# A change to a kernel

A Trainium2 kernel in Tile. Each change is traced through the code before it is run; then its result is given, and at the end why.

## The inputs

From the reference program:

~~~python
D_MODEL = 2048
BATCH = 1
SEQ = 256
DEPTH = 2
MLSTM_HEADS = 4
MLSTM_V_DIM = D_MODEL // (2 * MLSTM_HEADS)
MLSTM_QK_DIM = MLSTM_V_DIM // 2
MLSTM_CHUNK = 64
CONV_WIDTH = 4
HEAD_DIM = 64
ATTN_HEADS = D_MODEL // (2 * HEAD_DIM)
KV_HEADS = 4
WINDOW = 128
ATTN_BLOCK = WINDOW
D_FF = 4 * D_MODEL
NORM_EPS = 1e-6
N_MOD = 6
MLSTM_QK_W = MLSTM_HEADS * MLSTM_QK_DIM
MLSTM_V_W = MLSTM_HEADS * MLSTM_V_DIM
ATTN_Q_W = ATTN_HEADS * HEAD_DIM
ATTN_KV_W = KV_HEADS * HEAD_DIM
D_MIX = MLSTM_V_W + ATTN_Q_W
IN_SIZES = (MLSTM_QK_W, MLSTM_QK_W, MLSTM_V_W, MLSTM_V_W, MLSTM_HEADS, MLSTM_HEADS, ATTN_Q_W, ATTN_KV_W, ATTN_KV_W)
D_IN = sum(IN_SIZES)
kernel_name = 'hymba_mlstm_swa_sink_alibi_sandwich_adaln'
_drawn_inputs = setup_inputs
def setup_inputs(seed: int = 0) -> dict:
    key = jax.random.key(seed)
    ks = jax.random.split(key, 24)
    nrm = jax.random.normal
    L = DEPTH
    def gain(k, shape):
        return 1.0 + 0.05 * nrm(k, shape, jnp.float32)
    return {
        'x': nrm(ks[0], (BATCH, SEQ, D_MODEL), jnp.float32),
        'c': nrm(ks[1], (BATCH, D_MODEL), jnp.float32),
        'w_ada': 0.5 * D_MODEL ** -0.5 * nrm(ks[2], (L, D_MODEL, N_MOD * D_MODEL), jnp.float32),
        'b_ada': 0.02 * nrm(ks[3], (L, N_MOD * D_MODEL), jnp.float32),
        'g_pre_mix': gain(ks[4], (L, D_MODEL)),
        'g_post_mix': gain(ks[5], (L, D_MODEL)),
        'g_pre_mlp': gain(ks[6], (L, D_MODEL)),
        'g_post_mlp': gain(ks[7], (L, D_MODEL)),
        'w_in': D_MODEL ** -0.5 * nrm(ks[8], (L, D_MODEL, D_IN), jnp.float32),
        'conv_w': CONV_WIDTH ** -0.5 * nrm(ks[9], (L, CONV_WIDTH, 2 * MLSTM_QK_W), jnp.float32),
        'conv_b': 0.02 * nrm(ks[10], (L, 2 * MLSTM_QK_W), jnp.float32),
        'b_i': 0.1 * nrm(ks[11], (L, MLSTM_HEADS), jnp.float32),
        'b_f': jnp.linspace(3.0, 6.0, MLSTM_HEADS, dtype=jnp.float32)[None, :] + 0.1 * nrm(ks[12], (L, MLSTM_HEADS), jnp.float32),
        'g_mlstm_head': gain(ks[13], (L, MLSTM_HEADS, MLSTM_V_DIM)),
        'g_attn_out': gain(ks[14], (L, ATTN_Q_W)),
        'attn_sinks': 0.5 * nrm(ks[15], (L, ATTN_HEADS), jnp.float32),
        'w_out': D_MIX ** -0.5 * nrm(ks[16], (L, D_MIX, D_MODEL), jnp.float32),
        'w_up': D_MODEL ** -0.5 * nrm(ks[17], (L, D_MODEL, D_FF), jnp.float32),
        'w_down': D_FF ** -0.5 * nrm(ks[18], (L, D_FF, D_MODEL), jnp.float32),
    }
def setup_inputs(seed=0):
    import zlib
    import numpy as np
    out = dict(_drawn_inputs(seed))
    spreads = {}
    factors = {'g_post_mlp': 2.854,
     'conv_b': 8.0,
     'b_i': 64.0,
     'g_mlstm_head': 21.615,
     'g_attn_out': 11.638,
     'g_post_mix': 2.751,
     'attn_sinks': 3.57}
    for name, (base, spread) in spreads.items():
        noise = np.random.default_rng([zlib.crc32(name.encode()), seed]).standard_normal(out[name].shape)
        drawn = base * np.exp(spread * noise) if base else spread * noise
        out[name] = jnp.asarray(drawn.astype(out[name].dtype))
    for name, factor in factors.items():
        out[name] = (out[name] * factor).astype(out[name].dtype)
    return out
~~~

## The kernel

This version passes the check below. Parts that the changes do not touch are left out, as marked.

~~~python
from contextlib import ExitStack, nullcontext
import concourse.bass as bass
import concourse.tile as tile
from concourse import mybir
from concourse._compat import with_exitstack
F32 = mybir.dt.float32
F32R = mybir.dt.float32r
BF16 = mybir.dt.bfloat16
I32 = mybir.dt.int32
AF = mybir.ActivationFunctionType
ALU = mybir.AluOpType
AX = mybir.AxisListType
PSUM = bass.MemoryType.PSUM
P = 128
D = 2048
KT = D // P
S = 256
DEPTH = 2
EPS = 1e-6
NH = 4
DK = 128
DV = 256
BIG = 1e30
NL = 234
O_GPM, O_GPL, O_CW, O_CB, O_GM, O_GA, O_SK, O_BI = 0, 16, 32, 64, 72, 80, 88, 104
O_BA, O_GQM, O_GQL = 106, 202, 218
NCOL = DEPTH * NL
K_ID, K_DIST, K_CAUS = 0, 128, 512
NCONST = 640
@with_exitstack
def hymba_kernel(ctx: ExitStack, tc: tile.TileContext, x_d, c_d, cols_d, cons_d, wada_d,
                 wst_d, wsu_d, win_d, wg_d, wout_d, wup_d, wdn_d, out_d):
    nc = tc.nc
    G = nc.gpsimd
    strict = {"on": False, "last": {}}
    class Engine:
        def __init__(self, engine):
            self.engine = engine
# ... lines 39 to 43 left out
            def pinned(*args, **kw):
                if not strict["on"]:
                    with tc.issue_after(last):
                        return make(*args, **kw)
                made = tc.keep_in_program_order(make(*args, **kw))
                strict["last"][self] = made.ins
                return made
            return pinned
    V, A, T = Engine(nc.vector), Engine(nc.scalar), Engine(nc.tensor)
    def pool(name, bufs=1, **kw):
        return ctx.enter_context(tc.tile_pool(name=name, bufs=bufs, **kw))
# ... lines 55 to 63 left out
    smp = pool("small", bufs=4)
# ... lines 65 to 68 left out
    x = xp.tile([P, 2, D], F32, name="x")
    cols = cp.tile([P, NCOL], F32, name="cols")
    cons = cp.tile([P, NCONST], F32, name="cons")
    cact = cp.tile([P, D], F32, name="cact")
    zrow = cp.tile([4, P], F32, name="zrow")
    orow = cp.tile([4, P], F32, name="orow")
# ... lines 75 to 77 left out
    eps = cp.tile([P, 1], F32, name="eps")
# ... lines 79 to 81 left out
    YW = 2 * (DV + 1)
    CH = [slice(c * 512, (c + 1) * 512) for c in range(4)]
    TK = [slice(0, P), slice(P, S)]
    def ytile(name):
        return yp.tile([P, YW], F32, tag="y", name=name)[:, 0:512]
    def both_parts(name):
        return htp.tile([P, 4, 2, S], F32R, tag="ht", name=name)
    def square_sum(src, acc, name, **kw):
        jk = jkp.tile([P, 512], BF16, tag="jk", name=name)
        return A.activation(jk[:, :src.shape[-1]], src, AF.Square, accum_out=acc, **kw).ins
    def lcol(l, off, n):
        base = l * NL + off
        return cols[:, base:base + n]
    hold = {"hi": None, "lo": None, "ada": None}
    def rsqrt(ssq, n_over, n, name):
        v, y, t = [smp.tile([P, n], F32, tag=f"rs_{a}", name=f"{name}_{a}") for a in "vyt"]
        V.tensor_scalar(v, ssq, 1.0 / n_over, EPS, ALU.mult, ALU.add)
        V.tensor_scalar(y.bitcast(I32), v.bitcast(I32), -0.5, 1597463007.0, ALU.mult, ALU.add)
        V.tensor_scalar(v, v, -0.5, None, ALU.mult)
        for _ in range(3):
            V.tensor_tensor(t, y, y, ALU.mult)
            V.tensor_tensor(t, t, v, ALU.mult)
            last = V.scalar_tensor_tensor(y, t, 1.5, y, ALU.add, ALU.mult)
        hold["ada"] = last.ins
        return y
    def rsqrt_one(ssq, n_over, name):
        h, y, t = [smp.tile([P, 1], F32, tag=f"rs_{a}", name=f"{name}_{a}") for a in "vyt"]
        A.activation(y, ssq, AF.Sqrt, bias=eps, scale=1.0 / n_over)
        V.tensor_scalar(h, ssq, -0.5 / n_over, -0.5 * EPS, ALU.mult, ALU.add)
        V.reciprocal(y, y)
        V.tensor_scalar(t, y, y, h, ALU.mult, ALU.mult)
        V.scalar_tensor_tensor(y, t, 1.5, y, ALU.add, ALU.mult)
        return y
    SHA, SCA, GTA, SHM, SCM, GTM = range(6)
    plan = []
    def halves(kind, l, u, src):
        return [("w", [((kind, l, u), 8 * i)], src[i]) for i in range(2)]
    def ada_items(l, vs, j0=0, j1=KT // 2):
        return [("a", l, v, jp) for jp in range(j0, j1) for v in vs]
    def weave(ws, *segments):
        at = {}
        for ads, start, upto in segments:
            for k, a in enumerate(ads):
                at.setdefault(start + int(k * (upto - start) / len(ads)), []).append(a)
        for n, w in enumerate(ws):
            plan.append(w)
            plan.extend(at.pop(n, []))
        assert not at
    UV0, UKV, UQ0, UQ1, UQM, UKM, UV1, UO0, UO1 = range(9)
    FIRST = (UV0, UKV, UQ0, UQ1)
    NUP = (4, 2)
    LAST = (0, 1, 2, 3)
# ... lines 134 to 174 left out
    LA, RING, AHEAD = 2, 4, 5
    raws, splits, elsewhere = {}, {}, {}
    st = {"load": 0, "split": 0, "mm": 0, "ahead": LA + 1}
    modc = [colp.tile([P, 6, KT], F32, name=f"modc{l}") for l in range(DEPTH)]
    modn = {}
    def load_to(n):
        while st["load"] <= min(n, len(loads) - 1):
            k = st["load"]
            raw = rawp.tile([P, 2048], F32, tag="raw", name=f"raw{k}")
            nc.sync.dma_start(raw, loads[k])
            raws[k] = raw
            st["load"] += 1
    def behind(what):
        return tc.issue_after(hold[what]) if hold[what] is not None else nullcontext()
# ... lines 189 to 206 left out
    def ada_until(l, *vs, n=KT):
        while any(modn.get((l, v), 0) < n for v in vs):
            ada_op()
    def split_hi():
        s = st["split"]
        n, unit, kt, k0 = subs[s]
        while ada_fifo and ada_fifo[0][0] < n - 3:
            ada_op()
        load_to(n + AHEAD)
        raw = raws[n][:, k0 * 512:(k0 + 2) * 512].rearrange("p (a b) -> p a b", a=2)
        if s in elsewhere:
            hi, lo = elsewhere.pop(s)()
        else:
            hi = hip.tile([P, 2, 512], F32R, tag="whi", name=f"whi{s}")
            lo = lop.tile([P, 2, 512], F32R, tag="wlo", name=f"wlo{s}")
        with behind("hi"):
            A.activation(hi, raw, AF.Copy)
        splits[s] = (unit, kt, hi, lo, raw)
    def split_lo():
        s = st["split"]
        n = subs[s][0]
        unit, kt, hi, lo, raw = splits[s]
        if ada_fifo and ada_fifo[0][0] < n:
            ada_op()
        with behind("lo"):
            V.tensor_tensor(lo, raw, hi.bitcast(F32), ALU.subtract)
        splits[s] = (unit, kt, hi, lo)
        st["split"] += 1
    def split():
        split_hi()
        split_lo()
    def split_to(n):
        while st["split"] < min(n, len(subs)):
            split()
    def prefill(n=LA):
        split_to(st["mm"] + n)
    def take():
        s = st["mm"]
        st["mm"] += 1
        return splits.pop(s)
    class Task:
        def __init__(self, gen):
            self.gen, self.done = gen, False
            tasks.append(self)
        def advance(self):
            try:
                next(self.gen)
            except StopIteration:
                self.done = True
                tasks.remove(self)
        def finish(self):
            n = 0
            while not self.done:
                n += 1
                assert n < 500
                self.advance()
                if n > 3:
                    side()
    tasks = []
    live = {"x": 0, "w": 0, "t": 0, "q": 0}
    def side():
        for t in list(tasks):
            if not t.done:
                t.advance()
    def xalloc(name):
        live["x"] += 1
        assert live["x"] <= 4, name
        return ps_x.tile([P, 512], F32, tag="x", name=name)
    def xdone(n=1):
        live["x"] -= n
    class Unit:
        def __init__(self, name, unit, nk, act, body, spare=False, banks=2):
            self.unit, self.nk, self.act, self.body, self.spare = unit, nk, act, body, spare
            self.started = [False] * banks
            if spare:
                self.ps = [xalloc(f"{name}_{b}") for b in range(banks)]
            else:
                self.ps = [ps_mm.tile([P, 512], F32, tag="mm", name=f"{name}_{b}") for b in range(banks)]
        def mm(self, slab, **kw):
            unit, kt0, hi, lo = slab
            assert unit == self.unit, (unit, self.unit)
            for k in range(2):
                xh, xl = self.act(kt0 + k)
                self.body(self, xh, xl, hi[:, k, :], lo[:, k, :], kt0 + k, **kw)
        def slabs(self, n):
            for _ in range(n):
                prefill(st["ahead"])
                side()
                self.mm(take())
        def slabs_by_token(self):
            prefill(RING)
            four = [take() for _ in range(4)]
            for tok in range(2):
                for s in four:
                    if tok == 0:
                        side()
                    self.mm(s, toks=(tok,))
        def run(self, deep=0):
            self.slabs(self.nk // 2 - deep)
            for _ in range(deep):
                st["ahead"] += 1
                self.slabs(1)
            st["ahead"] = LA + 1
            return self.ps
        def products(self, o, b, pairs, kt):
            last = kt == self.nk - 1
            for i, (a, w) in enumerate(pairs):
                T.matmul(o, a, w, start=not self.started[b], stop=last and i == 2, skip_group_check=True)
                self.started[b] = True
    def body_xs(u, xh, xl, wh, wl, kt, toks=(0, 1)):
        for tok in toks:
            h, l_ = xh[:, TK[tok]], xl[:, TK[tok]]
            pairs = ((h, wh), (l_, wh), (h, wl)) if len(toks) > 1 else ((h, wh), (h, wl), (l_, wh))
            u.products(u.ps[tok], tok, pairs, kt)
    def body_ws(u, xh, xl, wh, wl, kt):
        for j in range(4):
            cs = slice(j * P, (j + 1) * P)
            u.products(u.ps[j // 2][:, (j % 2) * S:(j % 2) * S + S], j // 2,
                       ((wh[:, cs], xh), (wh[:, cs], xl), (wl[:, cs], xh)), kt)
    ONES = [(j, w) for j in range(4) for w in (1, 0)]
    TWOS = [(j + k, w) for j in (0, 2) for w in (1, 0) for k in range(2)]
    def body_wide(u, xh, xl, wh, wl, kt):
        for j, wide in ONES if kt % 8 else TWOS:
            cs = slice(j * P, (j + 1) * P)
            if wide:
                T.matmul(u.ps[j], wh[:, cs], u.act.both(kt), start=kt == 0, stop=False, skip_group_check=True)
            else:
                T.matmul(u.ps[j][:, 0:S], wl[:, cs], xh, start=False, stop=kt == u.nk - 1, skip_group_check=True)
    def body_mix(u, xh, xl, wh, wl, kt):
        for j in range(2):
            cs = slice(j * P, (j + 1) * P)
            u.products(u.ps[0][:, j * S:j * S + S], 0, ((wh[:, cs], xh), (wh[:, cs], xl), (wl[:, cs], xh)), kt)
        for tok in range(2):
            h, l_ = xh[:, TK[tok]], xl[:, TK[tok]]
            u.products(u.ps[1][:, tok * S:tok * S + S], 1,
                       ((h, wh[:, 256:512]), (l_, wh[:, 256:512]), (h, wl[:, 256:512])), kt)
    def pair(b):
        return b.rearrange("p (j t) -> p j t", j=2)
    gps = {}
    def gate_rows(l, v):
        while modn.get((l, v), 0) < KT or live["x"] > 3:
            yield
        ps = xalloc(f"psg{l}_{v}")
        T.transpose(ps[0:KT, 0:P], modc[l][:, v, :], ident)
        row = smp.tile([P, 4, P], F32, tag="hf", bufs=2, name=f"grow{l}_{v}")[0:KT, 0, :]
        V.tensor_copy(row, ps[0:KT, 0:P])
        xdone()
        dr = drp.tile([KT, P], F32, tag="gdr", name=f"gdr{l}_{v}")
        nc.sync.dma_start(dr, row)
        gp = gpp.tile([P, D], F32, tag="gp", name=f"gp{l}_{v}")
        nc.sync.dma_start(gp, dr.rearrange("a b -> (a b)").partition_broadcast(P))
        gps[l, v] = gp
    class PreNorm:
        def __init__(self, tag, l, vsc, vsh, yg=None, ssy=None):
            self.tag, self.l, self.vsc, self.vsh, self.yg, self.ssy = tag, l, vsc, vsh, yg, ssy
            self.xn, self.groups, self.r, self.sums = {}, {}, {}, {}
        def gain(self, tok):
            tot = smp.tile([P, 1], F32, tag="ssq1", name=f"sst{self.tag}_{tok}")
            V.tensor_reduce(tot, self.ssy[:, tok, :], AX.X, ALU.add)
            return rsqrt_one(tot, D, f"rp{self.tag}_{tok}")
        def sums_of(self, tok):
            if tok not in self.sums:
                self.sums[tok] = smp.tile([P, 3, 4], F32, tag="sums", name=f"sums{self.tag}_{tok}")
            return self.sums[tok]
        def old(self, tok, c):
            square_sum(x[:, tok, CH[c]], self.sums_of(tok)[:, 0, c:c + 1], f"jkx{self.tag}_{tok}_{c}")
        def branch(self, tok, c, waste):
            q, y = self.sums_of(tok), self.yg[c][tok]
            V.scalar_tensor_tensor(waste, y, 2.0, x[:, tok, CH[c]], ALU.mult, ALU.mult, accum_out=q[:, 1, c:c + 1])
            square_sum(y, q[:, 2, c:c + 1], f"jkb{self.tag}_{tok}_{c}")
        def step(self, c, tok, r, store=False):
            xc = x[:, tok, CH[c]]
            V.scalar_tensor_tensor(xc, self.yg[c][tok], r, xc, ALU.mult, ALU.add)
            if store:
                nc.sync.dma_start(out_d[tok, :, CH[c]], xc)
        def squares(self, tok):
            return smp.tile([P, 4], F32, tag="ssq4", name=f"sq{self.tag}_{tok}")
        def root(self, tok, sq):
            ssq = smp.tile([P, 1], F32, tag="ssq1", name=f"ssq{self.tag}_{tok}")
            V.tensor_reduce(ssq, sq, AX.X, ALU.add)
            self.r[tok] = rsqrt_one(ssq, D, f"rn{self.tag}_{tok}")
        def root_after(self, tok, r):
            q = smp.tile([P, 3], F32, tag="sums3", name=f"sum3{self.tag}_{tok}")
            v = smp.tile([P, 1], F32, tag="ssq1", name=f"ssq{self.tag}_{tok}")
            V.tensor_reduce(q, self.sums[tok], AX.X, ALU.add)
            V.tensor_scalar(v, q[:, 2:3], r, q[:, 1:2], ALU.mult, ALU.add)
            V.scalar_tensor_tensor(v, v, r, q[:, 0:1], ALU.mult, ALU.add)
            V.tensor_scalar(v, v, 0.0, 1.0 / D, ALU.max, ALU.mult)
            self.r[tok] = rsqrt_one(v, 1, f"rn{self.tag}_{tok}")
        def scale(self, tok, chunks, by=(1, 3)):
            for c in chunks:
                o = self.xn[c, tok] = ytile(f"xn{self.tag}_{c}_{tok}")
                if c in by:
                    A.activation(o, x[:, tok, CH[c]], AF.Copy, scale=self.r[tok])
                else:
                    V.tensor_scalar(o, x[:, tok, CH[c]], self.r[tok], None, ALU.mult)
        def norm(self, tok):
            sq = self.squares(tok)
            for c in range(4):
                square_sum(x[:, tok, CH[c]], sq[:, c:c + 1], f"jk{self.tag}_{tok}_{c}")
            self.root(tok, sq)
            self.scale(tok, range(4))
        def group(self, g, tok):
            hh, hl, mods, hf = self.begin(g, tok)
            ps = xalloc(f"pst{self.tag}_{g}_{tok}")
            for k in range(4):
                T.transpose(ps[:, k * P:(k + 1) * P], self.xn[g, tok][:, k * P:(k + 1) * P], ident)
            def scaled(ks):
                for k in ks:
                    A.activation(hf[:, k, :], ps[:, k * P:(k + 1) * P], AF.Identity, bias=mods[k][1], scale=mods[k][0])
                if 3 in ks:
                    xdone()
            return (lambda: scaled((0, 1)), lambda: scaled((2, 3)), lambda: A.activation(hh, hf, AF.Copy),
                    lambda: V.tensor_tensor(hl, hf, hh.bitcast(F32), ALU.subtract))
        def whole_group(self, g, tok):
            for f in self.group(g, tok):
                f()
        def group_fast(self, g, tok, between):
            hh, hl, mods, hf = self.begin(g, tok)
            ps = [xalloc(f"pst{self.tag}_{g}_{tok}_{i}") for i in range(2)]
            pk = [ps[k // 2][:, (k % 2) * P:(k % 2 + 1) * P] for k in range(4)]
            for k in range(4):
                T.transpose(pk[k], self.xn[g, tok][:, k * P:(k + 1) * P], ident)
            for k, (gc, sc) in enumerate(mods):
                A.activation(hh[:, k, :], pk[k], AF.Identity, bias=sc, scale=gc)
            between()
            for i in range(2):
                kk = slice(2 * i, 2 * i + 2)
                for k in range(2 * i, 2 * i + 2):
                    V.tensor_scalar(hf[:, k, :], pk[k], mods[k][0], mods[k][1], ALU.mult, ALU.add)
                V.tensor_tensor(hl[:, kk, :], hf[:, kk, :], hh[:, kk, :].bitcast(F32), ALU.subtract)
            xdone(2)
        def begin(self, g, tok):
            tag, l = self.tag, self.l
            ada_until(l, self.vsc, self.vsh, n=4 * g + 4)
            if g not in self.groups:
                self.groups[g] = both_parts(f"ht{tag}_{g}")
            hh, hl = [self.groups[g][:, :, a, TK[tok]] for a in range(2)]
            mods = [[modc[l][:, v, kt:kt + 1] for v in (self.vsc, self.vsh)] for kt in range(4 * g, 4 * g + 4)]
            return hh, hl, mods, smp.tile([P, 4, P], F32, tag="hf", bufs=2, name=f"hf{tag}_{g}_{tok}")
        def turn_in(self, xnT, tok, g0=0):
            for g in range(g0, 4):
                ps = xalloc(f"pst{self.tag}_{g}_{tok}")
                for k in range(4):
                    T.transpose(ps[:, k * P:(k + 1) * P], self.xn[g, tok][:, k * P:(k + 1) * P], ident)
                o = xnT[g][:, :, TK[tok]]
                p4 = ps.rearrange("p (k t) -> p k t", k=4)
                if g % 2:
                    A.activation(o, p4, AF.Copy)
                else:
                    V.tensor_copy(o, p4)
                xdone()
        def modulate(self, e, xnT, hfp):
            tag, l, g = self.tag, self.l, e // 2
            ada_until(l, self.vsc, self.vsh, n=2 * e + 2)
            if g not in self.groups:
                self.groups[g] = both_parts(f"ht{tag}_{g}")
            hh, hl = [self.groups[g][:, 2 * (e % 2):2 * (e % 2) + 2, a, :] for a in range(2)]
            hf = hfp.tile([P, 2, S], F32, tag="r", name=f"hfs{tag}_{e}")
            for k in range(2):
                kt = 2 * e + k
                src = xnT[g][:, kt % 4, :]
                gc, sc = [modc[l][:, v, kt:kt + 1] for v in (self.vsc, self.vsh)]
                if k % 2:
                    A.activation(hf[:, k, :], src, AF.Identity, bias=sc, scale=gc)
                else:
                    V.tensor_scalar(hf[:, k, :], src, gc, sc, ALU.mult, ALU.add)
            A.activation(hh, hf, AF.Copy)
            V.tensor_tensor(hl, hf, hh.bitcast(F32), ALU.subtract)
        def __call__(self, kt):
            t = self.groups[kt // 4][:, kt % 4]
            return t[:, 0, :], t[:, 1, :]
        def both(self, kt):
            return self.groups[kt // 4][:, kt % 4].rearrange("p a t -> p (a t)")
    def in_ht(t):
        v = t.rearrange("p (a k) b s -> p a k (b s)", a=2)
        return v[:, 0], v[:, 1]
    def in_s(tiles):
        return [t.rearrange("p (k b) s -> p k (b s)", k=2) for t in tiles]
    def spread(s0, places, later):
        for i, t in enumerate(places):
            elsewhere[s0 + 1 + i] = lambda t=t: t
        for i, f in enumerate(later):
            elsewhere[s0 + 8 + i] = f
    def turn(units, evac, early, nrm, make, staged=None):
        s0 = st["mm"]
        units[0].slabs(1)
        split_to(s0 + 7)
        rest = []
        for i, u in enumerate(units[1:]):
            if early is not None and i == 3:
                early(0)
            side()
            rest.append((u, take()))
            u.mm(rest[-1][1], toks=(0,))
            split_to(s0 + 8 + (early is not None))
        strict["on"] = True
        for u, slab in rest[:6]:
            u.mm(slab, toks=(1,))
        ahead = st["split"] > s0 + 8
        evac(0)
        r = nrm.gain(0)
        if not ahead:
            split_hi()
        nrm.root_after(0, r)
        nrm.step(0, 0, r)
        nrm.scale(0, (0,), ())
        nrm.step(1, 0, r)
        nrm.scale(0, (1,), ())
        steps = nrm.group(0, 0)
        units[-1].mm(rest[6][1], toks=(1,))
        for f in steps[:3]:
            f()
        nrm.step(2, 0, r)
        if not ahead:
            split_lo()
        split_hi()
        if early is not None:
            early(1)
        steps[3]()
        nrm.step(3, 0, r)
        split_lo()
        evac(1)
        steps = nrm.group(1, 0)
        unit = make[0]()
        four = [take() for _ in range(2)]
        for slab in four:
            unit.mm(slab, toks=(0,))
        r = nrm.gain(1)
        steps[0]()
        nrm.root_after(1, r)
        steps[1]()
        steps[2]()
        nrm.step(0, 1, r)
        nrm.scale(1, (0,), ())
        nrm.step(1, 1, r)
        nrm.scale(1, (1,), ())
        split_hi()
        steps[3]()
        def between():
            split_lo()
            nrm.step(2, 1, r)
        nrm.group_fast(0, 1, between)
        four.append(take())
        unit.mm(four[2], toks=(0,))
        steps = nrm.group(1, 1)
        unit.mm(four[0], toks=(1,))
        unit.mm(four[1], toks=(1,))
        split_hi()
        for f in steps:
            f()
        split_lo()
        nrm.step(3, 1, r)
        four.append(take())
        unit.mm(four[3], toks=(0,))
        for slab in four[2:]:
            unit.mm(slab, toks=(1,))
        units = [unit]
        strict["on"] = False
        hold["hi"], hold["lo"], hold["ada"] = [strict["last"][e] for e in (A, V, V)]
        for tok in range(2):
            nrm.scale(tok, range(2, 4))
        if staged:
            order, wide, small, done = staged
            xnT = {g: wide.tile([P, 4, S], F32, tag="sl", name=f"xnT{nrm.tag}_{g}") for g in (2, 3)}
            for tok in range(2):
                nrm.turn_in(xnT, tok, 2)
            strict["last"].clear()
            for m in make[1:]:
                units.append(m())
                units[-1].slabs(4)
            for e in range(4, 8):
                nrm.modulate(e, xnT, small)
                for u in order:
                    units[u].slabs(1)
                    if e == 7 and u < 3:
                        done(u, units[u])
            return units
        for g in (2, 3):
            for tok in range(2):
                nrm.whole_group(g, tok)
        strict["last"].clear()
        for m in make[1:]:
            units.append(m())
            units[-1].slabs(4)
        return units
    crow = gpp.tile([P, D], F32, tag="gp", name="crow")[0:1, :]
    nc.sync.dma_start(crow, c_d)
    nc.sync.dma_start(cols, cols_d)
    nc.sync.dma_start(cons, cons_d)
    for tok in range(2):
        nc.sync.dma_start(x[:, tok, :], x_d[tok])
    for c in range(4):
        ps = xalloc(f"psc{c}")
        T.matmul(ps, orow[0:1, :], crow[:, CH[c]], start=True, stop=True)
        sg = ytile(f"sgc{c}")
        A.activation(sg, ps, AF.Sigmoid)
        V.tensor_tensor(cact[:, CH[c]], ps, sg, ALU.mult)
        xdone()
    hT = PreNorm("a0", 0, SCA, SHA)
    starts = []
    for l in range(DEPTH):
        L = str(l)
        def unit(u, body, nm, spare=False):
            return Unit(f"{nm}{L}", ("in", l, u), KT, hT, body, spare)
        if l == 0:
            with tc.tile_pool(name="start", bufs=1) as stp, tc.tile_pool(name="start2", bufs=2) as stp2:
                xnT = [stp.tile([P, 4, S], F32, name=f"xnT{g}") for g in range(4)]
# ... lines 615 to 617 left out
                first = [unit(UV0, body_xs, "vm0"), unit(UKV, body_mix, "kva"),
                         unit(UQ0, body_ws, "qa0", True), unit(UQ1, body_ws, "qa1", True)]
                for e in range(8):
                    hT.modulate(e, xnT, stp2)
# ... lines 622 to 625 left out
        qkp = mix.enter_context(tc.tile_pool(name="qk" + L, bufs=3))
        vp = mix.enter_context(tc.tile_pool(name="v" + L, bufs=1))
        tp = mix.enter_context(tc.tile_pool(name="tmp" + L, bufs=2))
        fl = {}
        def walloc(name, count=1):
            live["w"] += count
            assert live["w"] <= 7, name
            return tp.tile([P, 384], F32, tag="w", bufs=7, name=name)
        def talloc(name):
            live["t"] += 1
            assert live["t"] <= 3, name
            return tp.tile([P, 2, S], F32, tag="t2k", bufs=3, name=name)
        ha = {}
        kaT = vp.tile([P, 2, S], F32, name=f"kaT{L}")
        vat = vp.tile([P, 2, S], F32, name=f"vat{L}")
        ssa = smp.tile([P, 2, 4], F32, tag="ssa", name=f"ssa{L}")
        mx, nm, sm, es = [vp.tile([P, 16, 2], F32, name=f"{n}{L}") for n in ("mx", "nm", "sm", "es")]
        sk = lcol(l, O_SK, 16)
        def evac_kv(ps):
            A.activation(kaT, pair(ps[0]), AF.Copy)
            A.activation(vat, pair(ps[1]), AF.Copy)
            fl["kv"] = True
            yield
        def evac_qa(un, u):
            live["q"] += 1
            qa = qkp.tile([P, 4, S], F32, tag="qk", name=f"qa{L}_{u}")
            for b in range(2):
                A.activation(qa[:, 2 * b:2 * b + 2, :], pair(un.ps[b]), AF.Copy, scale=0.125)
            if un.spare:
                xdone(2)
            fl["qa", u] = qa
            yield
        def by_group(t, u, i):
            return t.rearrange("p (u a i b) c -> p u i a b c", u=2, a=2, i=2, b=2)[:, u, i]
        def swa_pair(h, po):
            u, j, heads = h // 8, h % 4, (h, h + 4)
            live["w"] += 2
            pss = [xalloc(f"pss{L}_{g}") for g in heads]
            for c0, c1, tok, keys in ((0, P, 0, TK[0]), (P, 3 * P, 1, slice(0, S))):
                for a in range(2):
                    rows = slice(64 * a, 64 * a + 64)
                    T.matmul(pss[a][:, c0:c1], fl["qa", u][rows, j, TK[tok]], kaT[rows, u, keys],
                             start=True, stop=True)
            yield
            s = [walloc(f"s{L}_{g}", 0) for g in heads]
            for a, g in enumerate(heads):
                V.scalar_tensor_tensor(s[a], dist, -(2.0 ** (-8.0 * (g + 1) / 16.0)), pss[a][:, 0:384],
                                       ALU.mult, ALU.add)
                xdone()
                V.tensor_reduce(mx[:, g, 0:1], s[a][:, 0:P], AX.X, ALU.max)
                V.tensor_reduce(mx[:, g, 1:2], s[a][:, P:384], AX.X, ALU.max)
# ... lines 677 to 683 left out
            for a, g in enumerate(heads):
                while live["x"] > 3:
                    yield
                pt = xalloc(f"pt{L}_{g}")
                for b in range(3):
                    T.transpose(pt[:, b * P:(b + 1) * P], s[a][:, b * P:(b + 1) * P], ident)
                yield
                sT = walloc(f"sT{L}_{g}", 0)
                A.activation(sT, pt[:, 0:384], AF.Copy)
                xdone()
                yield
                vs = slice((g // 4) * 64, (g // 4) * 64 + 64)
                c0 = (2 * a + h % 2) * 64
                o0, o1 = po[:, c0:c0 + 64], po[:, 256 + c0:256 + c0 + 64]
                T.matmul(o0, sT[:, 0:P], vat[:, 0, vs], start=True, stop=True)
                T.matmul(o1, sT[:, P:2 * P], vat[:, 0, vs], start=True, stop=False)
                T.matmul(o1, sT[:, 2 * P:3 * P], vat[:, 1, vs], start=False, stop=True)
                live["w"] -= 1
        def swa_out(g, po):
# ... lines 703 to 712 left out
            for b in range(2):
# ... lines 714 to 717 left out
                V.tensor_tensor(o.rearrange("p a (h d) -> p a h d", h=2),
                                po[:, b * 256:b * 256 + 256].rearrange("p (a h d) -> p a h d", a=2, h=2),
                                smg[:, :, :, b].unsqueeze(3).broadcast_to([P, 2, 2, 64]), ALU.mult)
            xdone()
            yield
            for b in range(2):
                jk = jkp.tile([P, 512], BF16, tag="jk", name=f"jka{L}_{g}_{b}")
# ... lines 725 to 727 left out
        def swa():
            while ("qa", 0) not in fl or "kv" not in fl:
                yield
            pairs = [8 * u + 2 * i + b for u in range(2) for i in range(2) for b in range(2)]
            fly, nxt, outs, po = [], 0, [], None
            while nxt < 8 or fly or outs:
                for f in list(fly):
                    try:
                        next(f[0])
                    except StopIteration:
                        fly.remove(f)
                        live["q"] -= f[1] % 4 == 3
                        if f[1] % 2:
                            outs.append(swa_out(f[1] // 2, f[2]))
                            po = None
                for o in list(outs):
                    try:
# ... lines 745 to 758 left out
            sst = smp.tile([P, 2], F32, tag="ssq2", name=f"ssat{L}")
# ... lines 760 to 767 left out
        def conv_silu(ps, u, out_scale):
# ... lines 769 to 771 left out
            z = qkp.tile([P, 4, S], F32, tag="qk", name=f"z{L}_{u}")
# ... lines 773 to 792 left out
        wg = tp.tile([P, KT, 8], F32, tag="wg", bufs=1, name=f"wg{L}")
        wgh = tp.tile([P, KT, 8], F32R, tag="wgh", bufs=1, name=f"wgh{L}")
        wgl = tp.tile([P, KT, 8], F32R, tag="wgl", bufs=1, name=f"wgl{L}")
        gc = vp.tile([P, 20], F32, name=f"gc{L}")
        mp = vp.tile([4, 1], F32, name=f"mp{L}")
        def gates():
# ... lines 799 to 812 left out
            r1 = smp.tile([P, 2, S], F32, tag="hf", bufs=2, name=f"rows1{L}")
            r2 = smp.tile([P, 2, S], F32, tag="hf", bufs=2, name=f"rows2{L}")
# ... lines 815 to 853 left out
            while live["x"] > 3:
                yield
            psc = xalloc(f"pscol{L}")
            for i, (r_, c) in enumerate(((u_, 0), (u_, 1), (ub, 0), (emm, 0), (emm, 1))):
                T.transpose(psc[:, 4 * i:4 * i + 4], r_[:, TK[c]], ident[0:4, 0:4])
            V.tensor_copy(gc, psc[:, 0:20])
            xdone()
            live["t"] -= 1
            fl["g"] = g_
        va = {}
        frs = vp.tile([P, NH, 2], F32, name=f"frs{L}")
        def head(tok, h):
            return va[tok, h // 2][:, h % 2, 0:DV]
        def evac_v(ps, u):
            for tok in range(2):
                v_ = yp.tile([P, YW], F32, tag="y", name=f"va{L}_{tok}_{u}").rearrange("p (h d) -> p h d", h=2)
                G.memset(v_[:, :, DV:DV + 1], 1.0)
                A.activation(v_[:, :, 0:DV], pair(ps[tok]), AF.Copy)
                va[tok, u] = v_
            yield
        def mlstm_weights(h):
            pg = xalloc(f"pg{L}_{h}")
            T.matmul(pg[:, 0:S], ident[0:4, h:h + 1].broadcast_to([4, P]), fl["g"], start=True, stop=True)
            tm = walloc(f"tm{L}_{h}")
            for c in range(2):
                V.tensor_tensor(tm[:, TK[c]], pg[:, TK[c]], caus, ALU.add)
            V.tensor_copy(tm[:, S:S + P], pg[:, TK[1]])
            xdone()
            yield
            e = walloc(f"E{L}_{h}")
# ... lines 884 to 889 left out
            while live["x"] > 3:
                yield
            pq = xalloc(f"pq{L}_{h}")
            q, k = fl["z", 0], fl["z", 1]
            T.matmul(pq[:, 0:S], k[:, h, TK[0]], q[:, h, :], start=True, stop=True)
            T.matmul(pq[:, S:S + P], k[:, h, TK[1]], q[:, h, TK[1]], start=True, stop=True)
            V.tensor_tensor(e, e, pq[:, 0:384], ALU.mult)
            xdone()
            fl["E", h] = e
            yield
        def mlstm_w():
            while "g" not in fl or ("z", 1) not in fl:
                yield
            for h in range(NH):
                while live["x"] > 3 or live["w"] > 5:
                    yield
                yield from mlstm_weights(h)
            live["q"] -= 2
        def mlstm_out():
            while ("E", NH - 1) not in fl or (1, 1) not in va or "swa" not in fl:
                yield
            for h in range(NH):
                while live["x"] > 2:
                    yield
                ssm = smp.tile([P, 2], F32, tag="ssm", name=f"ssm{L}_{h}")
                rd = smp.tile([P, 2], F32, tag="rd", name=f"rd{L}_{h}")
                e = fl["E", h]
                pn = [xalloc(f"pn{L}_{h}_{c}") for c in range(2)]
                v0, v1 = [va[c, h // 2][:, h % 2, :] for c in range(2)]
                T.matmul(pn[0][:, 0:DV + 1], e[:, 0:P], v0, start=True, stop=True)
                T.matmul(pn[1][:, 0:DV + 1], e[:, P:2 * P], v0, start=True, stop=False)
                T.matmul(pn[1][:, 0:DV + 1], e[:, 2 * P:3 * P], v1, start=False, stop=True)
                live["w"] -= 1
                dn = smp.tile([P, 2], F32, tag="dn", name=f"dn{L}_{h}")
# ... lines 924 to 930 left out
                for c in range(2):
                    square_sum(pn[c][:, 0:DV], ssm[:, c:c + 1], f"jkm{L}_{h}_{c}", scale=rd[:, c:c + 1])
                    A.activation(head(c, h), pn[c][:, 0:DV], AF.Copy)
                xdone(2)
                rr = rsqrt(ssm, DV, 2, f"rm{L}_{h}")
                V.tensor_tensor(frs[:, h, :], rr, rd, ALU.mult)
                fl["hm", h] = True
                yield
        def ogate(ps, u):
# ... lines 940 to 944 left out
            yield
            while ("hm", 2 * u + 1) not in fl:
                yield
            for tok in range(2):
# ... lines 949 to 951 left out
            live["t"] -= 2
            fl["og", u] = True
        cg = {}
        def concat(i):
            while ("swa" if i < 2 else ("og", i - 2)) not in fl:
                yield
            gains = lcol(l, O_GA + 4 * i, 4) if i < 2 else lcol(l, O_GM + 4 * (i - 2), 4)
            def src(tok, k):
                if i < 2:
                    return ha[i, tok][:, k * P:(k + 1) * P]
                return va[tok, i - 2][:, k // 2, (k % 2) * P:(k % 2 + 1) * P]
            ct = both_parts(f"ct{L}_{i}")
            hh, hl = ct[:, :, 0, :], ct[:, :, 1, :]
            for q in range(2):
                while live["x"] > 3:
                    yield
                ps = xalloc(f"psct{L}_{i}_{q}")
                for kk in range(2):
                    for tok in range(2):
                        T.transpose(ps[:, kk * S + tok * P:kk * S + (tok + 1) * P], src(tok, 2 * q + kk), ident)
                for kk in range(2):
# ... lines 973 to 975 left out
                    V.scalar_tensor_tensor(hl[:, k, :], pk, gains[:, k:k + 1], hh[:, k, :].bitcast(F32),
                                           ALU.mult, ALU.subtract)
                xdone()
                yield
            cg[i] = (hh, hl)
# ... lines 981 to 999 left out
        Task(conv_silu(unit(UKM, body_ws, "km").run(), 1, 1.0))
        fl["gates"] = True
        Task(mlstm_w())
        Task(evac_v(unit(UV1, body_xs, "vm1").run(), 1))
        Task(mlstm_out())
        Task(ogate(unit(UO0, body_xs, "om0").run(), 0))
        uo1 = unit(UO1, body_xs, "om1")
        uo1.slabs(3)
        tcs = [Task(concat(0))]
        uo1.slabs(2)
        tcs.append(Task(concat(1)))
        uo1.slabs(3)
        tcs.append(Task(concat(2)))
        Task(ogate(uo1.ps, 1))
        tcs.append(Task(concat(3)))
        cT = lambda kt: (cg[kt // 4][0][:, kt % 4, :], cg[kt // 4][1][:, kt % 4, :])
        yg = [[None, None] for _ in range(4)]
        ssy = smp.tile([P, 2, 4], F32, tag="ssy", name=f"ssy{L}")
        hT2 = PreNorm("m" + L, l, SCM, SHM, yg, ssy)
        def evac_out(ps, c, tok):
            yg[c][tok] = ytile(f"yg{L}_{c}_{tok}")
            square_sum(ps[tok], ssy[:, tok, c:c + 1], f"jko{L}_{c}_{tok}")
            V.tensor_tensor(yg[c][tok], ps[tok], gps[l, GTA][:, CH[c]], ALU.mult)
            hT2.branch(tok, c, ps[tok])
            for k in ((0, 1), (2, 3), (), ())[c]:
                hT2.old(tok, k)
        def evac_out_task(ps, c):
            for tok in range(2):
                evac_out(ps, c, tok)
            yield
        tes = []
        for c in range(4):
            un = Unit(f"op{L}_{c}", ("out", l, c), KT, cT, body_xs)
            if c == 2:
                mlp = ExitStack()
                mlp.enter_context(tc.tile_pool(name="page" + L, bufs=1)).tile([P, 160], F32, name=f"page{L}")
                sp = mlp.enter_context(tc.tile_pool(name="s" + L, bufs=3))
                rp = mlp.enter_context(tc.tile_pool(name="r" + L, bufs=2))
                def s_place(i):
                    return in_s([sp.tile([P, 4, S], F32R, tag=f"s{a}", name=f"hi{L}_{i}{a}") for a in "hl"])
                spread(st["mm"] + 8, [s_place(i) for i in range(3)], [lambda i=i: s_place(3 + i) for i in range(3)])
            if c == 0:
                tcs[0].finish()
                tcs[1].finish()
                un.slabs(3)
                tcs[2].finish()
                un.slabs(2)
                tcs[3].finish()
                mix.close()
                un.slabs(3)
                ada_until(l, GTA)
                gate_a.finish()
            elif c < 3:
                un.run(3 if c == 2 else 0)
            if c < 3:
                tes.append(Task(evac_out_task(un.ps, c)))
        for t in tes:
            t.finish()
        sT_ = {}
        ysum = [[None, None] for _ in range(4)]
        ssm_ = smp.tile([P, 2, 4], F32, tag="ssy", name=f"ssm_{L}")
        nxt = PreNorm(f"a{l + 1}", l + 1, SCA, SHA, ysum, ssm_) if l + 1 < DEPTH else PreNorm("f", l, 0, 0, ysum, ssm_)
        def s_tiles(u):
            sT_[u] = [sp.tile([P, 4, S], F32R, tag=f"s{a}", name=f"s{a}{L}_{u}") for a in "hl"]
            return sT_[u]
        def evac_up(un, u):
            ps = un.ps
            sh, sl = s_tiles(u)
            for b in range(2):
                r = rp.tile([P, 2, S], F32, tag="r", name=f"r{L}_{u}_{b}")
# ... lines 1070 to 1074 left out
                if un.spare:
                    xdone()
                yield
        def evac_up_wide(un, u):
            ps = un.ps
            sh, sl = s_tiles(u)
            for b in range(2):
                r = rp.tile([P, 2, S], F32, tag="r", name=f"r{L}_{u}_{b}")
                shb = sh[:, 2 * b:2 * b + 2, :]
                for k in range(2):
                    A.activation(r[:, k, :], ps[2 * b + k][:, S:2 * S], AF.Copy)
                for k in range(2):
                    V.tensor_tensor(r[:, k, :], ps[2 * b + k][:, 0:S], r[:, k, :], ALU.add)
                if un.spare:
                    xdone(2)
                V.scalar_tensor_tensor(r, r, 0.0, r, ALU.max, ALU.mult)
                A.activation(shb, r, AF.Copy)
                V.tensor_tensor(sl[:, 2 * b:2 * b + 2, :], r, shb.bitcast(F32), ALU.subtract)
                yield
        def evac_up_tokens(un, u):
            ps = un.ps
            sh, sl = s_tiles(u)
            for tok in range(2):
                r = rp.tile([P, 2, S], F32, tag="r", name=f"r{L}_{u}_{tok}")
                A.activation(r, pair(ps[tok]), AF.Relu)
                V.tensor_tensor(r, r, r, ALU.mult)
                yield
                pt = ps[tok]
                for k in range(4):
                    T.transpose(pt[:, k * P:(k + 1) * P], r[:, k // 2, (k % 2) * P:(k % 2 + 1) * P], ident)
                p4 = pt.rearrange("p (k t) -> p k t", k=4)
                A.activation(sh[:, :, TK[tok]], p4, AF.Copy)
                V.tensor_tensor(sl[:, :, TK[tok]], p4, sh[:, :, TK[tok]].bitcast(F32), ALU.subtract)
                yield
        tups = {}
        def up_done(u, un):
            tups[u] = Task((evac_up if u else evac_up_tokens)(un, u))
        tc.keep_in_program_order(A.activation(smp.tile([P, 1], F32, tag="ssq1", name=f"table{L}"), eps, AF.Sqrt))
        ups = turn([un] * 8, lambda tok: evac_out(un.ps, 3, tok), None, hT2,
                   [lambda u=u: Unit(f"up{L}_{u}", ("up", l, u), KT, hT2, body_ws if u else body_xs, u > 1)
                    for u in range(NUP[l])], None if l else (LAST, sp, rp, up_done))
        if l:
            for u, un in enumerate(ups):
                un.slabs(4)
                up_done(u, un)
        gate_m = Task(gate_rows(l, GTM))
        def up(u):
            un = Unit(f"up{L}_{u}", ("up", l, u), KT, hT2, body_wide, u % 2 == 1 or u == 2, 4)
            un.run()
            tups[u] = Task(evac_up_wide(un, u))
        def evac_down(ps, e, c, tok):
            if e == 0:
                ysum[c][tok] = ytile(f"ys{L}_{c}_{tok}")
                A.activation(ysum[c][tok], ps[tok], AF.Copy)
                return
            yt = ysum[c][tok]
            V.tensor_tensor(yt, yt, ps[tok], ALU.add)
            if e == 7:
                square_sum(yt, ssm_[:, tok, c:c + 1], f"jkd{L}_{c}_{tok}")
                o = yt
                if c == 3:
                    o = smp.tile([P, 4, P], F32, tag="hf", bufs=2, name=f"yl{L}_{tok}").rearrange("p a b -> p (a b)")
                V.tensor_tensor(o, yt, gps[l, GTM][:, CH[c]], ALU.mult)
                ysum[c][tok] = o
                if l + 1 < DEPTH:
                    nxt.branch(tok, c, ps[tok])
                    for k in ((0, 1), (2, 3), (), ())[c]:
                        nxt.old(tok, k)
        def evac_down_task(un, e, c):
            for tok in range(2):
                evac_down(un.ps, e, c, tok)
            if un.spare:
                xdone(2)
            yield
        def down(e, c):
            def hs(kt):
                sh, sl = sT_[2 * e + kt // 4]
                return sh[:, kt % 4, :], sl[:, kt % 4, :]
            if c == 0:
                tups[2 * e].finish()
                tups[2 * e + 1].finish()
            return Unit(f"dn{L}_{e}_{c}", ("dn", l, (e, c)), 8, hs, body_xs, e > 0 and c < 2)
        for e in range(8):
            if e < 7:
                if 2 * e + 2 >= NUP[l]:
                    up(2 * e + 2)
            else:
                gate_m.finish()
            for c in range(4):
                previous, un = un, down(e, c)
                if (e, c) == (7, 3):
                    break
                if l == 0 and (e, c) == (7, 2):
                    continue
                deep = l == 0 and (e, c) == (7, 1)
                if deep:
                    later = [lambda: in_s([sp.tile([P, 4, S], F32R, tag=f"s{a}", name=f"hi0_{a}") for a in "hl"])]
                    spread(st["mm"] + 4, [in_ht(both_parts(f"hi{i}")) for i in range(3)], later)
                un.run(3 if deep else 0)
                td = Task(evac_down_task(un, e, c))
# ... lines 1175 to 1181 left out
        def evac_last(tok):
            evac_down(un.ps, 7, 3, tok)
        if l + 1 < DEPTH:
            hT = nxt
            starts = turn([previous] * 4 + [un] * 4, evac_last, lambda *a: evac_down(previous.ps, 7, 2, *a), hT,
                          [lambda: Unit(f"vm0{l + 1}", ("in", l + 1, UV0), KT, hT, body_xs),
                           lambda: Unit(f"kva{l + 1}", ("in", l + 1, UKV), KT, hT, body_mix)])
        else:
            un.slabs_by_token()
            strict["on"] = True
            for tok in range(2):
                evac_last(tok)
                r = nxt.gain(tok)
                for c in range(4):
                    nxt.step(c, tok, r, store=True)
            strict["on"] = False
            strict["last"].clear()
        mlp.close()
def kernel(**inputs):
    import numpy as _np
# ... lines 1202 to 1208 left out
    def colsof(m):
        return m.reshape(m.shape[0], -1, P).transpose(0, 2, 1)
    cols = _np.zeros((P, NCOL), f4)
    for l in range(Lr):
# ... lines 1213 to 1221 left out
        cols[:, b0 + O_GQL:b0 + O_GQL + 16] = colsof(a["g_post_mlp"])[l]
        cols[:, b0 + O_SK:b0 + O_SK + 16] = a["attn_sinks"][l][None, :]
        cols[0:4, b0 + O_BI] = a["b_i"][l]
        cols[4:8, b0 + O_BI] = a["b_f"][l]
    cons = _np.zeros((P, NCONST), f4)
    r = _np.arange(P)
    cons[:, K_ID:K_ID + P] = _np.eye(P, dtype=f4)
    d0 = r[:, None] - r[None, :]
    cur = _np.where(d0 >= 0, d0, BIG)
    prev = _np.where(d0 < 0, d0 + P, BIG)
    cons[:, K_DIST:K_DIST + 384] = _np.concatenate([cur, prev, cur], 1)
    cons[:, K_CAUS:K_CAUS + P] = _np.where(r[:, None] > r[None, :], BIG, 0.0)
    def tiles(w):
        Lw, K, N = w.shape
        return w.reshape(Lw, K // 1024, 2, 4, P, N // 512, 512).transpose(0, 5, 1, 2, 4, 3, 6).reshape(
            Lw, N // 512, K // 1024, 2, P, 2048)
# ... lines 1238 to 1265 left out
    for name, v in feeds.items():
        v = _np.ascontiguousarray(v)
        arrays[f"in_{name}_dram"] = v
        args.append(nc.dram_tensor(f"in_{name}_dram", v.shape, _mybir.dt.from_np(v.dtype), kind="ExternalInput").ap())
    args.append(nc.dram_tensor("out_0_dram", (2, P, D), _mybir.dt.float32, kind="ExternalOutput").ap())
# ... lines 1271 to 1275 left out
~~~

## The check

Each version is built for the chip and then run in the instruction-level simulator with its race detector on. The run must end, and the outputs must be finite and agree with the reference within bounds. A version can fail by a data race, a semaphore race, a deadlock, NaN or inf, wrong values, a read of memory that it has not written, or a refusal by the build. The simulator fills memory that was never written with NaN and refuses most reads of bytes that still belong to an earlier tile. Tile gives a tile its slot at its first write; tiles of one tag take their slots in the order in which the code first writes them, while other ready work may be reordered; a deadlock over slots is found when the kernel is built.

## Change 1, to the kernel above

~~~diff
--- before.py
+++ after.py
@@ -488,6 +488,11 @@
             elsewhere[s0 + 1 + i] = lambda t=t: t
         for i, f in enumerate(later):
             elsewhere[s0 + 8 + i] = f
+    def idle_products(w, n):
+        ps = xalloc(f"idle{st['mm']}")
+        for _ in range(n):
+            T.matmul(ps, w[:, 0, 0:P], w[:, 1, :], start=True, stop=True)
+        xdone()
     def turn(units, evac, early, nrm, make, staged=None):
         s0 = st["mm"]
         units[0].slabs(1)
@@ -501,52 +506,51 @@
             u.mm(rest[-1][1], toks=(0,))
             split_to(s0 + 8 + (early is not None))
         strict["on"] = True
-        for u, slab in rest[:6]:
+        for u, slab in rest[:5]:
             u.mm(slab, toks=(1,))
         ahead = st["split"] > s0 + 8
         evac(0)
-        r = nrm.gain(0)
+        r0 = nrm.gain(0)
         if not ahead:
             split_hi()
-        nrm.root_after(0, r)
-        nrm.step(0, 0, r)
+        nrm.root_after(0, r0)
+        nrm.step(0, 0, r0)
         nrm.scale(0, (0,), ())
-        nrm.step(1, 0, r)
+        if early is not None:
+            early(1, 1)
+        nrm.step(1, 0, r0)
         nrm.scale(0, (1,), ())
-        steps = nrm.group(0, 0)
-        units[-1].mm(rest[6][1], toks=(1,))
-        for f in steps[:3]:
-            f()
-        nrm.step(2, 0, r)
         if not ahead:
             split_lo()
         split_hi()
+        split_lo()
+        steps = nrm.group(0, 0)
+        for u, slab in rest[5:]:
+            u.mm(slab, toks=(1,))
+        for f in steps[:3]:
+            f()
         if early is not None:
-            early(1)
+            early(1, 2)
         steps[3]()
-        nrm.step(3, 0, r)
-        split_lo()
         evac(1)
         steps = nrm.group(1, 0)
         unit = make[0]()
         four = [take() for _ in range(2)]
         for slab in four:
             unit.mm(slab, toks=(0,))
-        r = nrm.gain(1)
+        idle_products(four[0][2], 12)
+        r1 = nrm.gain(1)
         steps[0]()
-        nrm.root_after(1, r)
+        nrm.root_after(1, r1)
         steps[1]()
         steps[2]()
-        nrm.step(0, 1, r)
+        nrm.step(0, 1, r1)
         nrm.scale(1, (0,), ())
-        nrm.step(1, 1, r)
+        nrm.step(1, 1, r1)
         nrm.scale(1, (1,), ())
         split_hi()
         steps[3]()
-        def between():
-            split_lo()
-            nrm.step(2, 1, r)
-        nrm.group_fast(0, 1, between)
+        nrm.group_fast(0, 1, split_lo)
         four.append(take())
         unit.mm(four[2], toks=(0,))
         steps = nrm.group(1, 1)
@@ -556,7 +560,9 @@
         for f in steps:
             f()
         split_lo()
-        nrm.step(3, 1, r)
+        for tok, r in ((0, r0), (1, r1)):
+            for c in (2, 3):
+                nrm.step(c, tok, r)
         four.append(take())
         unit.mm(four[3], toks=(0,))
         for slab in four[2:]:
@@ -1032,7 +1038,7 @@
             un = Unit(f"op{L}_{c}", ("out", l, c), KT, cT, body_xs)
             if c == 2:
                 mlp = ExitStack()
-                mlp.enter_context(tc.tile_pool(name="page" + L, bufs=1)).tile([P, 160], F32, name=f"page{L}")
+                mlp.enter_context(tc.tile_pool(name="page" + L, bufs=1)).tile([P, 64], F32, name=f"page{L}")
                 sp = mlp.enter_context(tc.tile_pool(name="s" + L, bufs=3))
                 rp = mlp.enter_context(tc.tile_pool(name="r" + L, bufs=2))
                 def s_place(i):
@@ -1122,15 +1128,17 @@
             un = Unit(f"up{L}_{u}", ("up", l, u), KT, hT2, body_wide, u % 2 == 1 or u == 2, 4)
             un.run()
             tups[u] = Task(evac_up_wide(un, u))
-        def evac_down(ps, e, c, tok):
+        def evac_down(ps, e, c, tok, part=0):
             if e == 0:
                 ysum[c][tok] = ytile(f"ys{L}_{c}_{tok}")
                 A.activation(ysum[c][tok], ps[tok], AF.Copy)
                 return
             yt = ysum[c][tok]
-            V.tensor_tensor(yt, yt, ps[tok], ALU.add)
-            if e == 7:
-                square_sum(yt, ssm_[:, tok, c:c + 1], f"jkd{L}_{c}_{tok}")
+            if part != 2:
+                V.tensor_tensor(yt, yt, ps[tok], ALU.add)
+                if e == 7:
+                    square_sum(yt, ssm_[:, tok, c:c + 1], f"jkd{L}_{c}_{tok}")
+            if e == 7 and part != 1:
                 o = yt
                 if c == 3:
                     o = smp.tile([P, 4, P], F32, tag="hf", bufs=2, name=f"yl{L}_{tok}").rearrange("p a b -> p (a b)")
~~~

### Trace

1. Hunks in the diff's order.
 - `idle_products` is added: one `xalloc` bank (tag `x`), n matmuls, `xdone`, no reader.
 - `turn`, first part: `rest[:6]` becomes `rest[:5]`; `r` becomes `r0`; `early(1)` splits into `early(1, 1)` and `early(1, 2)`; splits move ahead of `group(0, 0)`; the slabs in `rest[5:]` run after its transposes; `step(2, 0)` and `step(3, 0)` leave this place.
 - `turn`, middle: `idle_products(four[0][2], 12)`; `r` becomes `r1`; `between` becomes `split_lo`, so `step(2, 1)` leaves.
 - `turn`, end: four steps, chunks 2 and 3 for tokens 0 and 1, after `group(1, 1)`.
 - `page` shrinks from 160 to 64 columns.
 - `evac_down` gains `part`.

2. Is the idle matmul legal? `take()` gives `(unit, kt, hi, lo)`, so `four[0][2]` is `hi`, [P, 2, 512] F32R. `w[:, 0, 0:P]` is 128x128, `w[:, 1, :]` is 128x512, and the output is one [P, 512] F32 bank, which meets the 512-column limit that the Trainium skill gives on its PSUM page. `hi` was written by a split before `take`. Counting `live["x"]`: `group(0, 0)` returned its bank in `steps[1]`; `group(1, 0)` holds one and the idle bank makes two. `group_fast` later takes two over the same base with no `side()` between, and the assertion is at most 4. The new count is no higher than that existing one.

3. Are previous's token 1 sums complete at `early(1, 1)`? In the second call `units = [previous] * 4 + [un] * 4`. `units[0].slabs(1)` does both tokens of slab 0; `rest[0..2]` are previous, `rest[3..6]` are un. `rest[:5]` runs token 1 for all of previous and two of un. The remaining two run before `evac(1)`. Token 0 of un is finished in the first loop, before `evac(0)`. Both evacuations read finished groups.

4. Does splitting `evac_down` lose a write? Part 1 does `V.tensor_tensor(yt, yt, ps[tok], ALU.add)` and the square sum; part 2 does the gain, `ysum[c][tok] = o` and `nxt.branch`. Part 0 does both, so `early(0)` and `evac_last` are as before. `gain(1)` reads `ssm_[:, 1, :]` after column 2 (part 1) and column 3 (`evac(1)`). `root_after(1, r1)` reads the `branch` sums after part 2. `branch` reads x chunk 2 before any token 1 step changes it. No gap here.

5. Do the splits still number what `take` needs? Eight slabs are used first, then two go to `four`. With `ahead` false, hi, lo, hi, lo takes 8 to 10; with `ahead` true, one pair takes 9 to 10. Could a `split_hi` now placed before `rest[5:]` lock up if it needs a slot held by those slabs? T's transposes need `xn[0, 0]`, written by `nrm.scale(0, (0,), ())`, earlier on V than the `split_lo` calls. T then runs `rest[5:]` without needing the new `hi`, so a slot would come free. No cycle there.

6. `r0` now lives to the end. Tag `rs_y` in `smp` has 4 slots: `r0`, `r[0]`, `r1`, `r[1]`. Exactly four are live and `turn` asks for no fifth before the late steps in its printed lines (`ada_op` is left out). The final `scale` of chunks 2 and 3 still follows the four deferred steps.

7. What else do the deferred steps keep alive? `step(c, tok, r)` reads `self.yg[c][tok]`. In the first kind of turn this is a `y` tile; that pool's size is left out. In the turn from layer 0 to layer 1, `nxt = PreNorm(..., ysum, ssm_)`, and for `c == 3` the tile is
 `o = smp.tile([P, 4, P], F32, tag="hf", bufs=2, name=f"yl{L}_{tok}")`.
 So `yl0_0` and `yl0_1` occupy slots of tag `hf`, which has two. `begin` takes from the same tag: `smp.tile([P, 4, P], F32, tag="hf", bufs=2, name=f"hf{tag}_{g}_{tok}")`.

8. Slots by hand, version before: `evac(0)` writes `yl0_0` in slot 0; `group(0, 0)` uses slot 1 and ends at `steps[3]()`; `step(3, 0, r)` frees slot 0; `evac(1)` writes `yl0_1`; one slot then serves `group(1, 0)`, `group_fast(0, 1)` and `group(1, 1)` in turn, and `step(3, 1, r)` closes the last.

9. Slots by hand, version after: `evac(0)` writes `yl0_0` in slot 0. `group(0, 0)` writes its `hf` in slot 1; `steps[3]()` reads it last and frees it. `evac(1)` writes `yl0_1` in slot 1. `step(3, 0, r0)` has not been issued, so both slots are taken. `group(1, 0)` then needs a slot for its `hf`, first written by `scaled((0, 1))` in `steps[0]()`.

10. Can a late step run early and free one? The last readers are `nrm.step(3, 0, r0)` and `nrm.step(3, 1, r1)`, both in the final loop under `strict["on"]`. There `pinned` applies `tc.keep_in_program_order`, so V keeps its written order. Earlier on V stands `group(1, 0)`'s `V.tensor_tensor(hl, hf, hh.bitcast(F32), ALU.subtract)` from `steps[3]()`, which reads the `hf` that has no slot. The circle is: the A write of `hf` waits for a `yl` release; the release waits for `step(3, *)`; that V instruction waits behind the `hl` subtraction; the subtraction waits for the A write. Even apart from V's order, tag order puts `group_fast` and `group(1, 1)` behind the same blocked slot. `__getattr__` is partly left out, but its printed strict branch carries this point.

11. Does another turn meet it first? In the two turns from `out` to `up`, `evac_out` uses `ytile`, so `hf` carries only group tiles. The last layer's ending does not call `turn`. `page` at 64 columns only reduces space. The circle belongs to the layer 0 to layer 1 turn, which is always built with `DEPTH = 2`.

12. Forecast: the circle over the two `hf` slots follows from fixed orders and does not depend on timing, so it is certain on every schedule. The other places close: the idle bank, the split evacuation, the split order and the lifetime of `r0`. The build should find a slot deadlock before any value is computed.

Verdict before the run: it deadlocks (chance of passing: 4 in 100).

### Result

The version deadlocked.

~~~text
DeadlockException: Deadlock detected!
Tile raw331_10051 (needed by I-10052, InstDMACopy from kernel.py::184) is waiting for a slot of tag 'raw' of pool 'raw' (bufs=6); all of that tag's slots are held by raw325_9567, raw326_9587, raw327_9605, raw328_9665, raw329_9681, raw330_9911.
Tile hfa1_1_0_9843 (needed by I-9886, InstActivation from kernel.py::48) is waiting for a slot of tag 'hf' of pool 'small' (bufs=2); all of that tag's slots are held by yl0_0_9763, yl0_1_9837.
If the tiles on a line above must be live at the same time, raise bufs= for their tag or give some of them another tag.
  line 1279, in kernel: with _tile.TileContext(nc) as tc:
~~~

## Trying a fix

Steps 9 and 10 found this: I-9886 needs `hfa1_1_0`, while `yl0_0` and `yl0_1` fill both `hf` slots; the `raw331` line is likely downstream. The repair needs slots outside `hf`. Tag `r`, two slots of 512 columns, is idle once `tups[15]` finishes.

~~~diff
--- before.py
+++ after.py
@@ -1142,5 +1142,5 @@
                 o = yt
                 if c == 3:
-                    o = smp.tile([P, 4, P], F32, tag="hf", bufs=2, name=f"yl{L}_{tok}").rearrange("p a b -> p (a b)")
+                    o = rp.tile([P, 2, S], F32, tag="r", name=f"yl{L}_{tok}").rearrange("p a b -> p (a b)")
                 V.tensor_tensor(o, yt, gps[l, GTM][:, CH[c]], ALU.mult)
                 ysum[c][tok] = o
~~~

Both `yl` tiles now sit in `rp`, so `hf` serves only group tiles, each released before a later one needs it. `rp` gains no slot or width, its activation tiles finish before column 3 of the last down pass, and `mlp.close()` follows the last steps. The remaining risks are the shifted `page` layout, the size of the `y` pool and a deadlock in the left-out split machinery; the printed counts make them modest. Chance of passing: 85 in 100.

The patched version passed the check.

The pass confirms that the build orders the turn with both `yl` tiles in tag `r`; it was not run on a chip. The patch removes the circle and gives up no part of the change. The `yl` tiles now wait for slots of tag `r`, whose activation tiles have been read by then. "`hf` serves only group tiles" holds within the turns only: `grow`, `rows1` and `rows2` share the tag elsewhere. "Left-out split machinery" is true only in part: `split_hi` and `split_lo` are printed, while `ada_op` and the lines that build `subs` and `loads` are not. No run tested the smaller `page` alone.

## Why change 1 failed

The deciding rule is that a slot stays held until its tile's last reader, and that a reader pinned behind the waiting work cannot release it. It comes from the code's program order under `strict["on"]` and from the message. Before the change, `nrm.step(3, 0, r)` stood ahead of `evac(1)`, so at most one `yl` tile was live there and the group tiles always had the other slot.

On a chip. The build stops while the instructions are being ordered, so no program exists and nothing reaches a chip.

The trace in hindsight. The forecast was right. Steps 7 to 10 decided it and hold: the slot count gives the waiter and the holders that the message names. The `raw` line was not forecast; the patch leaves tag `raw` as it was and the build then passes, so that wait had no separate cause. Step 10 leaned on the partly left-out `__getattr__`, though its printed strict branch was enough; step 7 noted the unprinted size of the `y` pool, and step 6 set aside `ada_op`, and neither decided anything. No second fault was named, and the pass of the patched version fits steps 2 to 6, which found no other fault.

To carry over. When a change postpones the last reader of a tile, count the live tiles of its tag from the first write to the new last read, including every other tile name that shares the tag, against `bufs`. A count above `bufs` makes a tile wait; it is a deadlock only when every reader that would free a slot is itself ordered behind that waiting tile.
